# A change to a kernel

A Trainium2 kernel in raw Bass. Each change is traced through the code before it is run; then its result is given, and at the end why.

## The inputs

From the reference program:

~~~python
D_MODEL = 2048
BATCH = 1
SEQ = 256
DEPTH = 2
CHUNK = 64
QBLOCK = 128
N_A_LAYERS = DEPTH // 2
N_B_LAYERS = DEPTH - N_A_LAYERS
EXPAND = 2
W_A = EXPAND * D_MODEL
POOL_WINDOWS = (2, 4, 8, 16)
N_POOL_GROUPS = len(POOL_WINDOWS)
G_A = W_A // N_POOL_GROUPS
N_HEADS = 16
QK_NOPE = 128
QK_ROPE = 64
QK_HEAD = QK_NOPE + QK_ROPE
V_HEAD = 128
KV_LORA = 512
Q_LORA = 512
W_B = N_HEADS * V_HEAD
ROPE_THETA = 10000.0
EPS = 1e-6
DEPTH_2 = 1
HEAD_DIM = 64
A_HEADS = 16
A_KV_HEADS = 2
WINDOW = 128
BLOCK = 128
B_HEADS = 16
KV_RANK = 256
IDX_HEADS = 16
IDX_DIM = 64
TOPK_MAX = 256
NUM_BUCKETS = 32
MAX_DISTANCE = 128
D_FF = 5632
CONV_WIDTH = 3
NEG_INF = -1e30
IDX_SCALE = IDX_DIM ** -0.5 * IDX_HEADS ** -0.5
MIX_WIDTH = (A_HEADS + B_HEADS) * HEAD_DIM
A_Q = A_HEADS * HEAD_DIM
A_KV = A_KV_HEADS * HEAD_DIM
B_Q = B_HEADS * HEAD_DIM
I_Q = IDX_HEADS * IDX_DIM
IN_WIDTH = A_Q + 2 * A_KV + B_Q + KV_RANK + I_Q + IDX_DIM + IDX_HEADS
_drawn_inputs = setup_inputs
def setup_inputs(seed=0):
    out = dict(first_inputs(seed))
    for name, value in second_inputs(seed + 1).items():
        if name != "x":
            out[name + "_2"] = value
    return out
def setup_inputs(seed=0):
    import zlib
    import numpy as np
    out = dict(_drawn_inputs(seed))
    spreads = {}
    factors = {'a_norm_g': 3.294,
     'a_scale': 4.562,
     'kv_norm_g': 8.0,
     'kv_latent_g': 8.0,
     'k_norm_g': 8.0,
     'b_norm_g': 8.0,
     'b_q_latent_g': 8.0,
     'b_q_norm_g': 8.0,
     'norm_attn_2': 17.196,
     'attn_sinks_2': 64.0,
     'kv_norm_2': 64.0,
     'norm_ffn_2': 33.792,
     'conv_b_2': 62.104,
     'norm_final_2': 7.812,
     'b_mod_2': 3.54,
     'rel_bias_2': 8.0}
    for name, (base, spread) in spreads.items():
        noise = np.random.default_rng([zlib.crc32(name.encode()), seed]).standard_normal(out[name].shape)
        drawn = base * np.exp(spread * noise) if base else spread * noise
        out[name] = __import__('jax').numpy.asarray(drawn.astype(out[name].dtype))
    for name, factor in factors.items():
        out[name] = (out[name] * factor).astype(out[name].dtype)
    return out
~~~

## The kernel

This version passes the check below. Parts that the changes do not touch are left out, as marked.

~~~python
from contextlib import ExitStack
import numpy as np
import concourse.bass as bass
from concourse import mybir
F32 = mybir.dt.float32
F32R = mybir.dt.float32r
I32 = mybir.dt.int32
ALU = mybir.AluOpType
ACT = mybir.ActivationFunctionType
AX = mybir.AxisListType
P = 128
TOK = 256
HALVES = TOK // P
D = 2048
KD = D // P
# ... lines 16 to 22 left out
HEADS = 16
# ... lines 24 to 27 left out
HD = 64
TILES = HEADS * HD // P
# ... lines 30 to 34 left out
DFF = 5632
KF = DFF // P
FBLOCKS = DFF // 512
IDX_SCALE = HD ** -0.5 * HEADS ** -0.5
COL_QA, COL_KA, COL_VA, COL_QB, COL_C, COL_QI, COL_KW = 0, 1024, 1152, 1280, 2304, 2560, 3584
# ... lines 40 to 46 stand in the diff
SLAB_N = 512
SLAB = SLAB_K * SLAB_N
SC = P + TOK
V_A_NORM, V_A_SCALE, V_KV_NORM, V_KV_LAT, V_B_NORM, V_Q_LAT = 0, 16, 48, 64, 68, 84
V_NORM_ATTN, V_C, V_KV_NORM2, V_KN, V_QN, V_KR, V_QR, V_KRS, V_QRS = 88, 104, 120, 122, 123, 124, 125, 126, 127
V_BMOD, V_NORM_FFN, V_NORM_FIN, V_CONV, V_CONVB = 128, 224, 240, 256, 256 + 3 * KF
V_ROWS = V_CONVB + KF
# ... lines 54 to 88 left out
    cols, at = {}, 0
# ... lines 90 to 94 left out
LOW, MOD_AT, W_AT, MID, H_AT, FAR = 16512, 73824, 82048, 114816, 148288, 181056
MOD_RING = 3
MOD_RAW_AT = SB_END - MOD_RING * 4096
GROUP_AT = [0] + [40 + 56 * g for g in range(GROUPS)]
GATE_AT = [16, 72, 128, 168]
GATED_AT = [40, 96, 152, 192]
# ... lines 101 to 109 stand in the diff
        due = max(due, x + min(y - x, (n - a) * (y - x) // (b - a))) if n >= a else due
    return due
def pair_at(n):
    return PAIRS_AT + 8 * n
def is_query(k):
    return PAIRS_AT <= k < OUT_AT and (k - PAIRS_AT) % 8 in (2, 3)
def ff_at(i):
    return FF_AT + (16 + 24 * (i - 1) if i else 0)
class Count:
# ... lines 119 to 124 left out
    def total(self):
        return self.k
    def slot(self, ring):
        return self.k % ring
    def turn(self, ring, add=0):
        return self.k // ring + add
def two_block_kernel(nc, t, out, cols):
    fixed = ExitStack()
    with fixed:
        def home(start, end):
            at = [start]
            def sb(name, shape, dt=F32):
                tile = nc.alloc_sbuf_tensor_at(name, shape, dt, offset=at[0])
                at[0] += -(-4 * int(np.prod(shape[1:])) // 32) * 32
                assert at[0] <= end, (name, at[0], end)
                return tile
            return sb
        def sem(name):
            return fixed.enter_context(nc.semaphore(name))
# ... lines 144 to 146 left out
        tmp = [low(f"tmp{s}", [P, 4, TOK]) for s in range(2)]
        table = low("table", [P, cols["mask_rows"][0]])
        vec = low("vec", [P, V_ROWS])
        ones = low("ones", [P, TOK])
# ... lines 151 to 156 left out
        silu_c = low("silu_c", [P, KD])
# ... lines 158 to 165 left out
        x_inv = low("x_inv", [P, HALVES])
        warm = low("warm", [P, 1])
# ... lines 168 to 172 left out
        h_hi = h_sb("h_hi", [P, KD, TOK], F32R)
        h_lo = h_sb("h_lo", [P, KD, TOK], F32R)
# ... lines 175 to 179 left out
        acc = [fixed.enter_context(nc.psum_tensor(f"acc{s}", [P, 4, TOK], F32)) for s in range(2)]
        sums = fixed.enter_context(nc.psum_tensor("sums", [P, 2, 512], F32))
        side = fixed.enter_context(nc.psum_tensor("side", [P, 2, 512], F32))
# ... lines 183 to 190 left out
        rows = [mid(f"vec_rows{s}", [P, P]) for s in range(4)]
# ... lines 192 to 227 left out
        far = home(FAR + 16384, MOD_RAW_AT - 1024)
# ... lines 229 to 231 left out
        q_lo = far("q_lo", [P, 4, TOK], F32R)
        m_kinv = far("m_kinv", [P, 2 * TOK])
        mid = home(MID, H_AT)
# ... lines 235 to 241 stand in the diff
        ki_dup = sin
        ka_dup = far("ka_dup", [P, 2, TOK])
        va_tok = rms_inv[:, :].rearrange("p (h d) -> p h d", h=HALVES)
        wi_tok = far("wi_tok", [P, HALVES, HEADS])
        probT = [far(f"probT{s}", [P, 2, SC]) for s in range(2)]
        idx, idx_work = probT[0][:, 0, :], probT[1][:, 0, :]
        top8 = far("top8", [P, HALVES, 8])
        quota = far("quota", [P, HALVES])
# ... lines 250 to 261 left out
        y_tok = [mid(f"y_tok{m}", [P, HALVES, 512]) for m in range(4)]
# ... lines 263 to 265 left out
        raw_landed = [sem(f"raw_landed{s}") for s in range(RING)]
        hi_ready = sem("hi_ready")
        lo_ready = sem("lo_ready")
        slab_used = sem("slab_used")
        acc_taken = [sem(f"acc_taken{s}") for s in range(2)]
        ident_in, table_in, vec_in, rel_in, pos_in, bias_in, bias_out, sinks_in = map(sem, (
# ... lines 272 to 278 stand in the diff
        x_ready = sem("x_ready")
        x_squared, x_meaned, x_diag, x_spread = map(sem, ("x_squared", "x_meaned", "x_diag", "x_spread"))
        sq_added = sem("sq_added")
        sq_ready, sq_summed, std_ready, norm_ready, h_hi_ready, h_lo_ready = map(sem, (
            "sq_ready", "sq_summed", "std_ready", "norm_ready", "h_hi_ready", "h_lo_ready"))
        pool_ready, pool_hi_ready, pool_lo_ready = map(sem, ("pool_ready", "pool_hi_ready", "pool_lo_ready"))
        y_hi_ready, y_lo_ready = map(sem, ("y_hi_ready", "y_lo_ready"))
        csilu_ready, mod_summed, mod_ready = map(sem, ("csilu_ready", "mod_summed", "mod_ready"))
        mod_landed = [sem(f"mod_landed{s}") for s in range(MOD_RING)]
        lat_sq, lat_stat, lat_std, lat_norm, lat_hi_ready, lat_lo_ready = map(sem, (
            "lat_sq", "lat_stat", "lat_std", "lat_norm", "lat_hi_ready", "lat_lo_ready"))
        angle_ready, trig_ready, kr_ready, kr_done = map(sem, ("angle_ready", "trig_ready", "kr_ready", "kr_done"))
        m_ksq, m_sq, m_swapped, m_folded, gate_in, gate_ready, m_stat, m_std, m_recip, m_diag_ready, m_spread, m_kinv_ready, m_qk, m_score, m_max_ready, m_exp, m_prob_ready, \
            m_turned, m_turned_in, m_pv, m_out_ready, m_mix_hi, mix_lo = map(sem, (
                "m_ksq", "m_sq", "m_swapped", "m_folded", "gate_in", "gate_ready", "m_stat", "m_std", "m_recip", "m_diag_ready", "m_spread", "m_kinv_ready", "m_qk", "m_score", "m_max_ready",
                "m_exp", "m_prob_ready", "m_turned", "m_turned_in", "m_pv", "m_out_ready", "m_mix_hi", "mix_lo"))
        side_done, side_taken = map(sem, ("side_done", "side_taken"))
        idx_dots, idx_relu, idx_added = map(sem, ("idx_dots", "idx_relu", "idx_added"))
        att = []
        for kind in ("win", "sel"):
            att.append({n: sem(f"{kind}_{n}") for n in (
                "score", "max", "exp", "inv", "prob", "turned", "turned_in", "pv", "mix_hi", "mix_lo")})
        conv_silu_ready, f_hi_ready, f_lo_ready = map(sem, ("conv_silu_ready", "f_hi_ready", "f_lo_ready"))
        fin_ready, fin_turned, fin_inv = map(sem, ("fin_ready", "fin_turned", "fin_inv"))
        y_copied = sem("y_copied")
        y_scaled = [sem(f"y_scaled{m}") for m in range(4)]
        y_stored = sem("y_stored")
        dve_step = sem("dve_step")
        mod_used = sem("mod_used")
# ... lines 308 to 319 left out
        def _(sp):
            slabs, mod_loads = Count(), Count()
            def load_mod():
                while mod_loads.total() < MOD_RING or mod_loads.total() < min(6 * MOD_TILES, MOD_RING + mod_due(slabs.total() - RING - 1)):
                    n = mod_loads.total()
                    v, j, slot = n // MOD_TILES, n % MOD_TILES, n % MOD_RING
                    if n >= MOD_RING:
                        sp.wait_ge(mod_used, n + 1 - MOD_RING)
                    sp.dma_start(mod_raw[slot][:, :], t["w_mod_2"][0][(j // 2) * P:(j // 2 + 1) * P, bass.ds(v * D + (j % 2) * 1024, 1024)])\
                        .then_inc(mod_landed[slot], 16)
                    mod_loads.step()
            def load(src, k, n):
                sp.wait_ge(lo_ready, slabs.value(1))
# ... lines 333 to 337 left out
            def load_heads(src):
                sp.wait_ge(lo_ready, slabs.value(1))
# ... lines 340 to 360 left out
            def bias_load(kind, h):
                if h == 0:
# ... lines 363 to 365 left out
                    else:
                        sp.wait_ge(att[0]["max"], TILES)
# ... lines 368 to 384 left out
            def late_vectors():
                taps = t["conv_w_2"][0].rearrange("w (r c) -> (w r) c", c=P)
                sp.dma_start(rows[1][0:96, :], t["b_mod_2"][0].rearrange("(r c) -> r c", c=P)).then_inc(vec_in, 16)
                sp.dma_start(rows[1][96:112, :], t["norm_ffn_2"][0].rearrange("(r c) -> r c", c=P)).then_inc(vec_in, 16)
                sp.dma_start(rows[1][112:128, :], t["norm_final_2"].rearrange("(r c) -> r c", c=P)).then_inc(vec_in, 16)
                sp.dma_start(rows[2][:, :], taps[0:P, :]).then_inc(vec_in, 16)
                sp.dma_start(rows[3][0:3 * KF - P, :], taps[P:3 * KF, :]).then_inc(vec_in, 16)
                sp.dma_start(rows[3][3 * KF - P:4 * KF - P, :], t["conv_b_2"][0].rearrange("(r c) -> r c", c=P)).then_inc(vec_in, 16)
# ... lines 393 to 456 left out
            for i in range(FBLOCKS // 2):
                for a in range(2):
                    ff_up(i * 2 + (a + 1))
# ... lines 460 to 466 stand in the diff
        @block.gpsimd
        def _(gp):
            for row, swapped, g in ((V_KR, V_KRS, t["k_norm_g"]), (V_QR, V_QRS, t["b_q_norm_g"][0])):
                for rep in range(2):
                    gp.dma_start(rows[0][row:row + 1, rep * ROPE:(rep + 1) * ROPE], g[NOPE:QK].unsqueeze(0)).then_inc(rope_rows_in, 16)
                    for half in range(2):
                        lo = rep * ROPE + half * (ROPE // 2)
                        frm = NOPE + (1 - half) * (ROPE // 2)
                        gp.dma_start(rows[0][swapped:swapped + 1, lo:lo + ROPE // 2],
                                     g[frm:frm + ROPE // 2].unsqueeze(0)).then_inc(rope_rows_in, 16)
# ... lines 477 to 485 left out
            def scale(kind):
# ... lines 487 to 496 left out
        def _(act):
            slabs, done, macros, groups, lats = (Count() for _ in range(5))
            def split(n):
                for _ in range(n):
                    s = slabs.slot(RING)
                    act.wait_ge(raw_landed[s], slabs.turn(RING, 1) * 16)
                    act.wait_ge(slab_used, slabs.value(1))
# ... lines 504 to 510 left out
            def product(n):
                done.step(n)
                act.wait_ge(slab_used, done.value(RING))
                s = macros.slot(2)
                return s
            def taken(ins):
                ins.then_inc(acc_taken[macros.slot(2)], 1)
                macros.step()
            vec_src = [
                (0, V_A_NORM, 16, t["a_norm_g"][0]), (0, V_A_SCALE, 32, t["a_scale"][0]), (0, V_KV_NORM, 16, t["kv_norm_g"]),
# ... lines 521 to 528 stand in the diff
            def square(m, o):
                act.activation(o[:, :, :], xT[:, 4 * m:4 * m + 4, :], ACT.Square).then_inc(sq_ready, 1)
            def square_added(m):
                by = macros.total() - 4 + m
                act.wait_ge(acc_taken[by % 2], by // 2 + 2)
                if m >= 2:
                    act.wait_ge(sq_added, sq_adds.value(m - 1))
                square(m, tmp[min(m, 1)])
            def root():
                groups.step()
                act.wait_ge(sq_summed, groups.value())
                act.activation(rms_std[:, :], rms_sum, ACT.Sqrt, bias=eps[:, :], scale=1.0 / D).then_inc(std_ready, 1)
# ... lines 541 to 557 left out
            for m in range(4):
                act.wait_ge(x_in[m], 16)
                for half in range(HALVES):
                    o = flat(tmp[half][:, :, :]) if m < 2 else mod_acc[:, half * 1024:(half + 1) * 1024]
                    last = act.activation(o[:, m % 2 * 512:(m % 2 + 1) * 512], x_tok[:, half, m * 512:(m + 1) * 512],
                                          ACT.Square, accum_out=x_sq[:, half, m:m + 1])
                last.then_inc(x_squared, 1)
            split(1)
# ... lines 566 to 577 stand in the diff
            def pooled_hi(q):
                pools.step()
                act.wait_ge(pool_ready, pools.value())
                act.activation(pool_hi[:, 4 * q:4 * q + 4, :], tmp[q][:, :, :], ACT.Copy).then_inc(pool_hi_ready, 1)
            def gate_silu(q):
                s = product(8)
                taken(act.activation(gate_a[:, 4 * q:4 * q + 4, :], acc[s][:, :, :], ACT.Silu))
            def y_split(g, q):
                done.step(4)
                act.wait_ge(acc_taken[macros.slot(2)], macros.turn(2, 2))
                macros.step()
                hi = y_two[g == 2][0]
                act.activation(hi[:, 4 * q:4 * q + 4, :], tmp[q][:, :, :], ACT.Copy).then_inc(y_hi_ready, 1)
# ... lines 591 to 627 left out
            def after_taken():
                act.wait_ge(acc_taken[macros.slot(2)], macros.turn(2, 2))
# ... lines 630 to 634 left out
            def latent_root(k):
                act.wait_ge(lat_stat, lats.value())
                act.activation(rms_std[:, :], lat_sum, ACT.Sqrt, bias=eps[:, :], scale=1.0 / (k * P)).then_inc(lat_std, 1)
            def latent_hi(a, hi, k):
                act.wait_ge(lat_norm, lats.value())
                act.activation(hi[:, :, :], a[:, 0:k, :], ACT.Copy).then_inc(lat_hi_ready, 1)
# ... lines 641 to 674 left out
            def m_stage_k(slot):
# ... lines 676 to 679 left out
                act.activation(tmp[0][:, 0:2, :], acc[s][:, 0:2, :], ACT.Square).then_inc(m_ksq, 1)
            def m_stage_q():
# ... lines 682 to 684 left out
                act.activation(qr_sq[:, :], acc[s][:, 2, :], ACT.Square).then_inc(m_sq, 1)
                return s
            def m_swap(s):
                act.wait_ge(m_qk, pairs.value(1))
                swap_halves(qr_swap, (acc[s][0:ROPE, 2, :], acc[s][ROPE:P, 2, :])).then_inc(m_swapped, 1)
                pairs.step()
            def m_roots():
                act.wait_ge(m_stat, pairs.value())
                act.activation(m_root[:, :], m_squares, ACT.Sqrt, bias=eps[:, :], scale=1.0 / QK).then_inc(m_std, 1)
# ... lines 694 to 698 left out
            def m_turn_in():
                act.wait_ge(m_turned, heads.value())
                act.activation(m_probT[:, :, :], sums[:, :, 0:SC], ACT.Copy).then_inc(m_turned_in, 1)
            def m_spread_in():
                act.wait_ge(m_spread, pairs.value())
                act.activation(m_kinv[:, :], sums[:, 1, :], ACT.Copy, scale=QK ** -0.5).then_inc(m_kinv_ready, 1)
            def m_silu(p):
                act.wait_ge(gate_in, p + 2)
                act.activation(gate_b[:, 2 * p:2 * p + 4, :], gate_b[:, 2 * p:2 * p + 4, :], ACT.Silu).then_inc(gate_ready, 1)
            def m_hi(p, n=1):
                act.wait_ge(m_out_ready, p + n)
                c = slice(2 * p, 2 * (p + n))
                act.activation(h_hi[:, c, :], gate_b[:, c, :], ACT.Copy).then_inc(m_mix_hi, 1)
# ... lines 712 to 750 left out
            split_to(OUT_AT + 9)
            m_exps()
            split_to(OUT_AT + 11)
            m_turn_in()
            split_to(OUT_AT + 14)
            m_hi(PAIRS - 1)
            done.step(32)
# ... lines 758 to 765 stand in the diff
            def take_proj(m):
                s = product(8)
                taken(act.activation(proj[:, 4 * m:4 * m + 4, :], acc[s][:, :, :], ACT.Copy))
            def attention_step(kind, q, at):
                sm = att[kind]
                if 0 <= q - 2:
# ... lines 772 to 774 left out
                    act.activation(o, sums[:, 0, 0:TOK], ACT.Copy).then_inc(sm["mix_hi"], 1)
                split_to(at + 4)
                if 0 <= q - 1 < TILES:
                    p = q - 1
                    act.wait_ge(sm["turned"], p + 1)
                    act.activation(probT[p % 2][:, :, :], sums[:, :, 0:SC], ACT.Copy).then_inc(sm["turned_in"], 1)
# ... lines 781 to 806 left out
            for p in range(TILES):
# ... lines 808 to 811 left out
                act.activation(prob[p % AHEAD][:, :, :], side[:, :, 0:SC], ACT.Relu).then_inc(idx_relu, 1)
                if p == 3:
                    take_proj(4)
                    act.wait_ge(acc_taken[(macros.total() - 1) % 2], (macros.total() - 1) // 2 + 2)
                    act.activation(tmp[0][:, 0:2, :], proj[:, T_C:T_C + 2, :], ACT.Square).then_inc(lat_sq, 1)
# ... lines 817 to 822 left out
            act.wait_ge(att[0]["mix_hi"], TILES)
            for u in range(2):
                act.activation(h_hi[:, 4 * u:4 * u + 4, :], proj[:, 4 * u:4 * u + 4, :], ACT.Copy).then_inc(win_split, 1)
# ... lines 826 to 835 left out
            split_to(SEL_AT + 3)
            for q in range(TILES + 2):
                attention_step(1, q, SEL_AT + 2 * q)
                if q <= TILES:
                    split_to(SEL_AT + 2 * q + 5)
            done.step(16)
# ... lines 842 to 849 stand in the diff
            def ff_u():
                act.wait_ge(acc_taken[macros.slot(2)], macros.turn(2, 2))
                macros.step()
                act.activation(conv_silu[:, :, :], conv[:, :, :], ACT.Silu).then_inc(conv_silu_ready, 1)
            def ff_g(a):
                act.wait_ge(acc_taken[macros.slot(2)], macros.turn(2, 2))
                macros.step()
                act.activation(f_hi[a][:, :, :], f_raw[:, :, :], ACT.Copy).then_inc(f_hi_ready, 1)
# ... lines 858 to 870 left out
            act.activation(y_tok[0][:, :, :], side[:, :, :], ACT.Copy).then_inc(y_copied, 1)
            square_added(3)
            act.wait_ge(fin_turned, 2)
            act.activation(y_tok[1][:, :, :], side[:, :, :], ACT.Copy).then_inc(y_copied, 1)
            groups.step()
            act.wait_ge(sq_summed, groups.value())
            act.activation(x_ms[:, :], sums[:, 0, 0:HALVES], ACT.Sqrt, bias=eps[:, :], scale=1.0 / D).then_inc(std_ready, 1)
            act.wait_ge(fin_turned, 3)
            act.wait_ge(fin_inv, 1)
# ... lines 880 to 885 stand in the diff
            dve.sem_inc(lo_ready, RING)
            for s in acc_taken:
                dve.sem_inc(s, 1)
            for s in (mod_ready, m_qk):
# ... lines 890 to 895 left out
            def mod_tiles():
                while mod_at.total() < mod_due(slabs.total()):
                    n, j = mod_at.total(), mod_at.slot(MOD_TILES)
                    x, o = mod_raw[n % MOD_RING], mod_acc[:, j % 2 * 1024:(j % 2 + 1) * 1024]
                    dve.wait_ge(mod_landed[n % MOD_RING], mod_at.turn(MOD_RING, 1) * 16)
# ... lines 901 to 909 left out
            def split(n):
                for _ in range(n):
                    s = slabs.slot(RING)
                    dve.wait_ge(hi_ready, slabs.value(1))
# ... lines 914 to 925 left out
            def taken(ins):
                ins.then_inc(acc_taken[macros.slot(2)], 1)
# ... lines 928 to 932 left out
            for m in range(4):
                dve.wait_ge(x_turned, m + 1)
                dve.tensor_copy(xT[:, 4 * m:4 * m + 4, :], acc[m % 2][:, :, :]).then_inc(x_ready, 1)
# ... lines 936 to 942 left out
                last = dve.tensor_scalar(rms_std[:, half * P:(half + 1) * P], tab("ident"), x_inv[:, half:half + 1], None, ALU.mult)
# ... lines 944 to 972 left out
            def norm(first, gain, shift=None, inv=rms_inv[:, :]):
# ... lines 974 to 976 left out
                for j in range(KD // 2):
                    low(j)
                    if j + 2 < KD // 2:
                        scaled(j + 2)
            sq_adds, squares = Count(), Count()
            def add_squares(m):
                if m >= 2:
                    dve.wait_ge(sq_added, sq_adds.value())
                dve.wait_ge(sq_ready, squares.value(m + 1))
# ... lines 986 to 992 stand in the diff
            scaled, low = norm_parts(0, lambda c: col(V_A_NORM + c), inv=rms_sum)
            scaled(0)
            scaled(1)
            for j in range(KD // 2):
                low(j)
                split(1)
# ... lines 999 to 1004 stand in the diff
                    taken(dve.tensor_tensor(xT[:, bass.ds(m, 4), :], acc[s][:, :, :], xT[:, bass.ds(m, 4), :], ALU.add))
                else:
                    for n in range(4):
                        x = flat(xT[:, bass.ds(m + n, 1), :])
                        last = dve.scalar_tensor_tensor(x, acc[s][:, n, :], mod[:, scale, bass.ds(m + n, 1)], x, ALU.mult, ALU.add)
                    taken(last)
            mods = Count()
            def take_mod(v):
                mods.step()
                dve.wait_ge(mod_summed, mods.value())
                m = flat(mod[:, bass.ds(v, 1), :])
                dve.tensor_tensor(m, mod_cols, vec[:, bass.ds(v * KD + V_BMOD, KD)], ALU.add).then_inc(mod_ready, 1)
            dve.wait_ge(table_in, 16)
            dve.wait_ge(csilu_ready, 1)
            pools, ys = Count(), Count()
            def split_to(n):
                split(n - slabs.total())
            def pool(g, q):
# ... lines 1023 to 1031 left out
                dve.scalar_tensor_tensor(tmp[q][:, :, :], tmp[q][:, :, :], tab("rwindow", g, g + 1),
                                         acc[s][:, :, :], ALU.mult, ALU.subtract).then_inc(acc_taken[s], 1)
                dve.wait_ge(acc_taken[s], macros.turn(2, 2))
                macros.step()
                dve.tensor_copy(tmp[q][:, :, 0:PAD], first16[:, :, :]).then_inc(pool_ready, 1)
            def pooled_lo(q):
# ... lines 1038 to 1040 left out
                dve.tensor_tensor(pool_lo[:, c, :], tmp[q][:, :, :], f32(pool_hi[:, c, :]), ALU.subtract).then_inc(pool_lo_ready, 1)
# ... lines 1042 to 1047 left out
            def y_low(g, q):
# ... lines 1049 to 1052 left out
                dve.tensor_tensor(lo[:, c, :], tmp[q][:, :, :], f32(hi[:, c, :]), ALU.subtract).then_inc(y_lo_ready, 1)
# ... lines 1054 to 1071 left out
            def gated(g):
                at = GATED_AT[g]
                split_to(at)
                for _ in range(2):
                    done.step(8)
                    dve.wait_ge(acc_taken[macros.slot(2)], macros.turn(2, 2))
# ... lines 1078 to 1109 left out
            def added():
                by = macros.total() - 1
                dve.wait_ge(acc_taken[by % 2], by // 2 + 2)
# ... lines 1113 to 1168 left out
            dve.tensor_copy(lines[:, :], side[0:2 * HEADS, 1, 0:SC]).then_inc(line_ready, 1)
# ... lines 1170 to 1172 left out
            def take_gates(p):
# ... lines 1174 to 1176 left out
                dve.wait_ge(acc_taken[(macros.total() - 1) % 2], (macros.total() - 1) // 2 + 2)
# ... lines 1178 to 1182 left out
            def m_take_q(slot):
# ... lines 1184 to 1189 left out
                dve.tensor_tensor(qr[slot][:, :], qr[slot][:, :], qr_swap[:, :], ALU.add).then_inc(m_qk, 1)
# ... lines 1191 to 1227 left out
            def m_low(p, n=1):
# ... lines 1229 to 1231 left out
                dve.tensor_tensor(h_lo[:, c, :], gate_b[:, c, :], f32(h_hi[:, c, :]), ALU.subtract).then_inc(mix_lo, 1)
            for n in range(PAIRS):
# ... lines 1234 to 1257 left out
                if n == 5:
                    take_mod(3)
            split_to(OUT_AT + 7)
            m_low(PAIRS - 2)
            split_to(OUT_AT + 8)
            m_soft()
            split_to(OUT_AT + 10)
            m_scale()
            split_to(OUT_AT + 14)
# ... lines 1267 to 1278 stand in the diff
            dve.wait_ge(mod_ready, 6)
            dve.scalar_tensor_tensor(gain2[:, :], mod[:, 4, :], 1.0, col(V_NORM_FFN, KD), ALU.add, ALU.mult)
            done.step(58 + 4)
# ... lines 1282 to 1306 left out
            def mix_low(kind, p):
# ... lines 1308 to 1310 left out
                dve.tensor_tensor(h_lo[:, c, :], sums[:, 0, 0:TOK], f32(h_hi[:, c, :]), ALU.subtract).then_inc(sm["mix_lo"], 1)
            def windows_low(u):
                dve.wait_ge(win_split, u + 1)
                c = slice(4 * u, 4 * u + 4)
                dve.tensor_tensor(h_lo[:, c, :], proj[:, c, :], f32(h_hi[:, c, :]), ALU.subtract).then_inc(att[0]["mix_lo"], 1)
# ... lines 1316 to 1326 left out
            dve.tensor_copy(flat(va_tok), side[:, 1, 0:TOK]).then_inc(side_taken, 1)
# ... lines 1328 to 1341 left out
            for p in range(TILES):
                dve.wait_ge(idx_relu, p + 1)
# ... lines 1344 to 1354 left out
            latent_low(tmp[1], 2, lat_hi, lat_lo)
            link(dve.tensor_copy(idx_work[:, :], idx[:, :]))
            for r in range(TOPK // 8):
                for half, c in halves:
                    last = dve.max(top8[:, half, :], idx_work[:, c])
                link(last)
                if r < TOPK // 8 - 1:
                    for half, c in halves:
# ... lines 1363 to 1370 stand in the diff
            for half, c in halves:
                thr = top8[:, half, 7:8]
                dve.tensor_scalar(idx_work[:, c], idx[:, c], thr, None, ALU.is_gt)
                last = dve.tensor_scalar(equal[:, c], idx[:, c], thr, None, ALU.is_equal)
            link(last)
            for half, c in halves:
                dve.tensor_reduce(quota[:, half:half + 1], idx_work[:, c], AX.X, ALU.add)
                last = dve.tensor_tensor_scan(cum[:, c], ones[:, 0:c.stop - c.start], equal[:, c], 0.0, ALU.mult, ALU.add)
# ... lines 1379 to 1385 left out
            split_to(SEL_AT + 3)
            dve.wait_ge(bias_in, 16 * 2 * HEADS)
            for q in range(TILES + 2):
                attention_step(1, q, SEL_AT + 2 * q)
                if q % 2 == 0 and q < TILES:
                    add_product(4, 2 * q, scale=2)
# ... lines 1392 to 1405 stand in the diff
                s = product(8)
                def tap(w, n):
                    return col(V_CONV + w * KF + i * 4 + n)
                for n in range(4):
                    last = dve.tensor_scalar(conv[:, n, :], acc[s][:, n, :], tap(2, n), col(V_CONVB + i * 4 + n), ALU.mult, ALU.add)
                link(last)
                for n in range(4):
                    last = dve.scalar_tensor_tensor(conv[:, n, 1:TOK], acc[s][:, n, 0:TOK - 1], tap(1, n), conv[:, n, 1:TOK], ALU.mult, ALU.add)
# ... lines 1414 to 1424 left out
            for i in range(FBLOCKS):
# ... lines 1426 to 1430 left out
                ff_low(i % 2)
                if i:
# ... lines 1433 to 1441 stand in the diff
                    last = dve.tensor_scalar(x_gained[m][:, n, :], xT[:, 4 * m + n, :], col(V_NORM_FIN + 4 * m + n), None, ALU.mult)
                last.then_inc(fin_ready, 1)
                if m in (1, 2):
                    add_squares(m)
            norms.step()
# ... lines 1447 to 1457 stand in the diff
            last.then_inc(y_scaled[3], 1)
        @block.tensor
        def _(pe):
            slabs, macros, groups, h_groups, lats = (Count() for _ in range(5))
            pe.sem_inc(slab_used, RING)
            pe.sem_inc(m_pv, 2)
            ident = tab("ident")
            def mm(o, lhsT, rhs, start=False, stop=False):
                return pe.matmul(o, lhsT, rhs, start=start, stop=stop, skip_group_check=True)
            def w_slot(k, n):
# ... lines 1468 to 1470 left out
                pe.wait_ge(lo_ready, slabs.value(RING + 1))
                return hi, lo
            def set_free():
                s = macros.slot(2)
                pe.wait_ge(acc_taken[s], macros.turn(2, 1))
                macros.step()
                return s
            def gemm(n_slabs, x_hi, x_lo, tiles, k=SLAB_K, n=SLAB_N, before=None, x0=0, between=None, a=None, parts=None):
                if a is None:
                    a = acc[set_free()]
                for s in parts or range(n_slabs):
                    w = slabs.slot(RING)
                    hi = w_hi[w][:, 0:k * n].rearrange("p (k n) -> p k n", k=k)
                    lo = w_lo[w][:, 0:k * n].rearrange("p (k n) -> p k n", k=k)
                    if before:
                        before(s)
                    pe.wait_ge(hi_ready, slabs.value(1))
                    for i, (c0, rows) in enumerate(tiles):
                        for kk in range(k):
                            x = s * k + kk + x0
                            first = s == 0 and kk == 0 and i % 2 == 0
                            mm(a[0:rows, i, :], hi[:, kk, c0:c0 + rows], x_hi[:, x, :], start=first)
                            mm(a[0:rows, i, :], hi[:, kk, c0:c0 + rows], x_lo[:, x, :])
                        if between:
                            between(s)
                    pe.wait_ge(lo_ready, slabs.value(RING + 1))
                    for i, (c0, rows) in enumerate(tiles):
                        for kk in range(k):
                            x = s * k + kk + x0
                            end = s == n_slabs - 1 and kk == k - 1 and (i % 2 == 1 or i == len(tiles) - 1)
                            last = mm(a[0:rows, i, :], lo[:, kk, c0:c0 + rows], x_hi[:, x, :], stop=end)
                    last.then_inc(slab_used, 1)
# ... lines 1503 to 1519 stand in the diff
                def before(s):
                    pe.wait_ge(h_lo_ready, base + s + 1)
                return before
            pe.wait_ge(ident_in, 16)
            for m in range(4):
# ... lines 1525 to 1527 left out
                for n in range(4):
                    for half in range(HALVES):
# ... lines 1530 to 1543 stand in the diff
                pe.wait_ge(mod_used, mods.value() * MOD_TILES)
                if mods.total() > 1:
                    pe.wait_ge(mod_ready, mods.value())
                for n in range(KD):
                    last = mm(mod_cols[:, n:n + 1], mod_acc[:, n * P:(n + 1) * P], ones[:, 0:1], start=n == 0, stop=n == KD - 1)
                last.then_inc(mod_summed, 1)
            def mod_columns(per=1, guard=None):
                mods.step()
                at = Count()
                def between(s):
                    for _ in range(per):
                        n = at.total()
                        if n == KD:
                            return
                        if n == 0:
                            pe.wait_ge(mod_used, mods.value() * MOD_TILES)
                            pe.wait_ge(mod_ready, mods.value())
                            if guard:
                                guard()
                        last = mm(mod_cols[:, n:n + 1], mod_acc[:, n * P:(n + 1) * P], ones[:, 0:1], start=n == 0, stop=n == KD - 1)
                        if n == KD - 1:
                            last.then_inc(mod_summed, 1)
                        at.step()
                return between
# ... lines 1568 to 1574 left out
            def pool_out(g, sums_at=None):
                hi, lo = y_two[g == 2]
                for m in range(4):
                    gemm(4, hi, lo, four, before=gated, between=mod_columns() if m == sums_at else None)
                ys.step(2)
# ... lines 1580 to 1585 stand in the diff
                    gemm(8, h_hi, h_lo, four)
                for m in range(2):
                    gemm(4, pool_hi, pool_lo, four, before=pooled)
# ... lines 1589 to 1591 left out
            gemm(8, hk_hi, hk_lo, four, before=h_ready(8))
# ... lines 1593 to 1605 left out
            mm(side[0:2 * HEADS, 1, 0:SC], rel[0:CAUSAL_ROW + 1, :], tab("onehot", rows=CAUSAL_ROW + 1), start=True, stop=True).then_inc(line_sum, 1)
# ... lines 1607 to 1648 left out
            def turn(o, pr):
                for e in range(2):
                    for b in range(3):
                        c = slice(b * P, (b + 1) * P)
                        last = pe.transpose(o[:, e, c], pr[:, e, c], ident)
                return last
# ... lines 1655 to 1658 left out
            def m_turn():
                pe.wait_ge(m_prob_ready, heads.value())
                turn(sums, m_prob).then_inc(m_turned, 1)
# ... lines 1662 to 1679 left out
            def m_spreads():
                pe.wait_ge(m_diag_ready, pairs.value())
                mm(sums[:, 1, :], ones[:, 0:P], m_diag[:, :], start=True, stop=True).then_inc(m_spread, 1)
                heads.step()
            def stages(n):
                def before(s):
# ... lines 1686 to 1720 left out
            a0 = gemm(8, h_hi, h_lo, four, before=mixed_first, parts=range(7))
            a1 = gemm(8, h_hi, h_lo, four, before=mixed_second, parts=range(7))
            gemm(8, h_hi, h_lo, four, before=mixed_first, a=a0, parts=(7,))
# ... lines 1724 to 1731 stand in the diff
                        d = slice(e * HD, (e + 1) * HD)
                        last = mm(o[:, e, lo:lo + n], q[d, lo:lo + P], k[d, 0:n], start=lo == 0, stop=lo == P)
                return last
            def scores(kind, p):
                if p >= 1:
                    pe.wait_ge(att[kind]["max"], p)
                q, k = (proj[:, p, :], ka_dup[:, p // 4, :]) if kind == 0 else (proj[:, T_QB + p, :], kb[:, p, :])
                tile_scores(side, q, k).then_inc(att[kind]["score"], 1)
            def turned(kind, p):
# ... lines 1741 to 1744 left out
                turn(sums, prob[p % AHEAD]).then_inc(sm["turned"], 1)
# ... lines 1746 to 1764 left out
            def dup_keys():
                by = macros.total() - 2
                pe.wait_ge(acc_taken[by % 2], by // 2 + 2)
                pe.wait_ge(mod_ready, 6)
# ... lines 1769 to 1774 left out
            def index_keys():
                by = macros.total() - 2
                pe.wait_ge(acc_taken[by % 2], by // 2 + 2)
                pe.wait_ge(att[0]["max"], TILES)
# ... lines 1779 to 1783 left out
            def index_dots(p):
                if p == 0:
                    pe.wait_ge(side_taken, 2)
                else:
                    pe.wait_ge(idx_relu, p)
                tile_scores(side, proj[:, T_QI + p, :], ki_dup).then_inc(idx_dots, 1)
            def mixing(s):
# ... lines 1791 to 1796 left out
                if 0 <= k - WIN_AT < 2 * TILES + 3:
                    attention_step(0, k - WIN_AT)
                if k == KEYS_AT:
                    index_keys()
                if 0 <= k - DOTS_AT < TILES:
                    index_dots(k - DOTS_AT)
# ... lines 1803 to 1825 stand in the diff
                hi, lo = w_slot(1, SLAB)
                for i in range(TILES):
                    if r == 0 and i == 4:
                        sets.append(set_free())
                    o = acc[sets[i // 4]][:, i % 4, :]
                    c = slice(i * P, (i + 1) * P)
                    mm(o, hi[:, 0, c], lat_hi[:, r, :], start=r == 0 and i % 2 == 0)
# ... lines 1833 to 1856 left out
            def selected(s):
                mixing(s)
                pe.wait_ge(att[1]["mix_lo"], 2 * s + 2)
            a0 = gemm(4, h_hi, h_lo, four, x0=TILES, before=selected, parts=(0, 1))
            a1 = gemm(4, h_hi, h_lo, four, x0=TILES, before=selected, parts=(0, 1))
            for part in (2, 3):
                for a in (a0, a1):
# ... lines 1864 to 1870 stand in the diff
                    gemm(8, h_hi, h_lo, four, before=before)
            def ff_down(a):
                ffs.step()
                pe.wait_ge(f_lo_ready, ffs.value())
                for m in range(4):
                    gemm(2, f_hi[a], f_lo[a], four)
# ... lines 1877 to 1899 left out
            pe.wait_ge(y_copied, 1)
# ... lines 1901 to 1905 left out
            token_squares(tmp[1], False, True).then_inc(sq_summed, 1)
# ... lines 1907 to 1924 left out
~~~

## The check

Each version is built for the chip and then run in the instruction-level simulator with its race detector on. The run must end, and the outputs must be finite and agree with the reference within bounds. A version can fail by a data race, a semaphore race, a deadlock, NaN or inf, wrong values, a read of memory that it has not written, or a refusal by the build. The simulator fills memory that was never written with NaN and refuses most reads of bytes that still belong to an earlier tile.

## Change 1, to the kernel above

~~~diff
--- before.py
+++ after.py
@@ -40,7 +40,7 @@
 KW = HD + HEADS
 T_KA, T_VA, T_QB, T_C, T_QI = COL_KA // P, COL_VA // P, COL_QB // P, COL_C // P, COL_QI // P
 PROJ = COL_KW // P
-N_VEC = 17
+N_FIRST, N_LATE = 11, 6
 RING = 4
 AHEAD = 3
 SLAB_K = 2
@@ -101,9 +101,9 @@
 MOD_TILES = 2 * KD
 KV_AT, GATES_AT, PAIRS_AT, OUT_AT, IN2_AT, MIX_AT, FF_AT = 224, 241, 245, 305, 337, 399, 431
 LINES_AT, BIAS_STORE_AT, BIAS_LOAD_AT, BIAS_NEXT_AT = 250, 257, 327, 390
-DUP_AT, WIN_AT, KEYS_AT, DOTS_AT, LAT_AT, MOD_COLS_AT, SEL_AT = 363, 365, 382, 384, 389, 393, 403
+DUP_AT, WIN_AT, KEYS_AT, DOTS_AT, LAT_AT, SEL_AT = 363, 365, 382, 384, 389, 403
 MOD_PACE = ((16, 0), (62, 32), (74, 32), (122, 64), (134, 64), (188, 96), (202, 96), (214, 104), (241, 104), (285, 128),
-            (294, 128), (314, 148), (324, 148), (336, 160), (341, 160), (361, 179), (384, 192))
+            (294, 128), (314, 148), (324, 148), (336, 160), (341, 160), (363, 176), (385, 186), (396, 192))
 def mod_due(n):
     due = 0
     for (a, x), (b, y) in zip(MOD_PACE, MOD_PACE[1:]):
@@ -235,7 +235,7 @@
         proj = mid("proj", [P, PROJ, TOK])
         lat_hi = mid("lat_hi", [P, 2, TOK], F32R)
         lat_lo = mid("lat_lo", [P, 2, TOK], F32R)
-        kb = home(MOD_AT, W_AT)("kb", [P, TILES, TOK])
+        kb = proj[:, T_QI:T_QI + TILES, :]
         far = home(FAR, MOD_RAW_AT)
         bias = far("bias", [P, HEADS, TOK])
         kiwi = far("kiwi", [KW, TOK])
@@ -272,7 +272,7 @@
             "ident_in", "table_in", "vec_in", "rel_in", "pos_in", "bias_in", "bias_out", "sinks_in"))
         lines_out = sem("lines_out")
         win_split = sem("win_split")
-        rope_rows_in = sem("rope_rows_in")
+        rope_rows_in, first_in = sem("rope_rows_in"), sem("first_in")
         x_in = [sem(f"x_in{m}") for m in range(4)]
         const_set, x_turned, vec_turned, vec_ready, line_sum, line_ready = map(sem, (
             "const_set", "x_turned", "vec_turned", "vec_ready", "line_sum", "line_ready"))
@@ -460,7 +460,7 @@
                     ff_down(i * 2 + a)
             ff_down(FBLOCKS - 1)
             out_v = out[0].rearrange("(h p) d -> p h d", p=P)
-            for m in range(4):
+            for m in (0, 2, 3, 1):
                 sp.wait_ge(y_scaled[m], 1)
                 sp.dma_start(out_v[:, :, m * 512:(m + 1) * 512], y_tok[m][:, :, :]).then_inc(y_stored, 16)
             sp.wait_ge(y_stored, 64)
@@ -521,8 +521,9 @@
                 (0, V_KV_LAT, 4, t["kv_latent_g"]), (0, V_B_NORM, 16, t["b_norm_g"][0]), (0, V_Q_LAT, 4, t["b_q_latent_g"][0]),
                 (0, V_NORM_ATTN, 16, t["norm_attn_2"][0]), (0, V_C, 16, t["c_2"][0]), (0, V_KV_NORM2, 2, t["kv_norm_2"][0]),
                 (0, V_KN, 1, t["k_norm_g"][0:NOPE]), (0, V_QN, 1, t["b_q_norm_g"][0, 0:NOPE])]
+            assert len(vec_src) == N_FIRST
             for r, at, n, v in vec_src:
-                act.dma_start(rows[r][at:at + n, :], v.rearrange("(r c) -> r c", c=P)).then_inc(vec_in, 16)
+                act.dma_start(rows[r][at:at + n, :], v.rearrange("(r c) -> r c", c=P)).then_inc(first_in, 16)
             def sqrt_table():
                 act.activation(warm[:, :], eps[:, :], ACT.Sqrt)
             sq_adds = Count()
@@ -566,12 +567,12 @@
             act.wait_ge(x_meaned, 1)
             act.activation(x_ms[:, :], x_ms[:, :], ACT.Sqrt, bias=eps[:, :], scale=1.0 / D).then_inc(std_ready, 1)
             split(RING - 1)
-            act.wait_ge(vec_ready, 1)
-            act.activation(silu_c[:, :], vec[:, V_C:V_C + KD], ACT.Silu).then_inc(csilu_ready, 1)
             for j in range(KD // 2):
                 h_part(j)
                 if j >= 3:
                     split(1)
+            act.wait_ge(vec_ready, 1)
+            act.activation(silu_c[:, :], vec[:, V_C:V_C + KD], ACT.Silu).then_inc(csilu_ready, 1)
             pools = Count()
             def split_to(n):
                 split(n - slabs.total())
@@ -758,8 +759,9 @@
             macros.step(4)
             sqrt_table()
             for m in range(4):
-                split_to(OUT_AT + (20, 21, 29, 36)[m])
+                split_to(OUT_AT + (20, 21, 29, 33)[m])
                 square_added(m)
+            split_to(OUT_AT + 36)
             sq_adds.step(2)
             root()
             h_split(0)
@@ -842,8 +844,9 @@
             macros.step(4)
             sqrt_table()
             for m in range(4):
-                split_to(MIX_AT + (28, 29, 33, 36)[m])
+                split_to(MIX_AT + (28, 29, 33, 34)[m])
                 square_added(m)
+            split_to(MIX_AT + 36)
             sq_adds.step(2)
             root()
             h_split(3)
@@ -880,6 +883,10 @@
             for half in range(HALVES):
                 last = act.activation(y_tok[2][:, half, :], acc_banks[macros.slot(2)][:, half, :], ACT.Copy, scale=x_inv[:, half:half + 1])
             last.then_inc(y_scaled[2], 1)
+            act.wait_ge(y_copied, 2)
+            for half in range(HALVES):
+                last = act.activation(y_tok[1][:, half, :], y_tok[1][:, half, :], ACT.Copy, scale=x_inv[:, half:half + 1])
+            last.then_inc(y_scaled[1], 1)
         @block.vector
         def _(dve):
             slabs, done, macros, norms, lats, steps = (Count() for _ in range(6))
@@ -986,7 +993,7 @@
                 sq_adds.step()
                 dve.tensor_tensor(tmp[0][:, :, :], tmp[0][:, :, :], tmp[1][:, :, :], ALU.add).then_inc(sq_added, 1)
             dve.wait_ge(vec_turned, 1)
-            dve.tensor_copy(vec[:, :], side[:, 0, 0:V_ROWS]).then_inc(vec_ready, 1)
+            dve.tensor_copy(vec[:, 0:P], side[:, 0, 0:P]).then_inc(vec_ready, 1)
             norms.step()
             dve.wait_ge(vec_ready, 1)
             dve.wait_ge(x_spread, 1)
@@ -999,6 +1006,8 @@
                 if j + 2 < KD // 2:
                     scaled(j + 2)
             link(dve.memset(csum[:, :, 0:PAD], 0.0))
+            dve.wait_ge(vec_turned, 2)
+            dve.tensor_copy(vec[:, P:V_ROWS], side[:, 1, 0:V_ROWS - P]).then_inc(vec_ready, 1)
             def add_product(n_slabs, m, scale=None):
                 s = product(n_slabs)
                 if scale is None:
@@ -1267,12 +1276,13 @@
             m_gate(PAIRS - 1)
             m_low(PAIRS - 1)
             for m in range(4):
-                split_to(OUT_AT + (19, 20, 28, 36)[m])
+                split_to(OUT_AT + (19, 20, 28, 33)[m])
                 add_product((15, 1, 8, 8)[m], 4 * m)
                 if m in (1, 2):
                     split(2)
                     add_squares(m)
             squares.step(4)
+            split_to(OUT_AT + 36)
             norm_root()
             norm(24, lambda c: gain1[:, c:c + 1], shift=0)
             take_mod(4)
@@ -1363,8 +1373,6 @@
                         last = dve.match_replace(idx_work[:, c], top8[:, half, :], idx_work[:, c], -3e38)
                     link(last)
                 split(1)
-                if r == 1:
-                    take_mod(5)
                 if r in (3, 4):
                     windows_low(r - 3)
             cum, equal = prob[0][:, 0, :], prob[0][:, 1, :]
@@ -1392,14 +1400,17 @@
                 if q <= TILES:
                     split_to(SEL_AT + 2 * q + 5)
             for m in range(4):
-                split_to(MIX_AT + (27, 28, 32, 36)[m])
+                split_to(MIX_AT + (27, 28, 32, 33)[m])
                 add_product((7, 1, 4, 4)[m], 4 * m, scale=2)
                 if m in (1, 2):
                     split(2)
                     add_squares(m)
             squares.step(4)
+            split_to(MIX_AT + 36)
             norm_root()
             norm(32, lambda c: gain2[:, c:c + 1], shift=3)
+            take_mod(5)
+            dve.wait_ge(mod_ready, 7)
             ffs = Count()
             def ff_conv(i):
                 ffs.step()
@@ -1433,9 +1444,9 @@
                     for m in range(4):
                         split_to(ff_at(i) + 22 + 2 * m)
                         add_product(2, 4 * m, scale=5)
-            split_to(FF_AT + 24 * FBLOCKS)
             dve.wait_ge(f_lo_ready, FBLOCKS)
             for m in range(4):
+                split_to(FF_AT + 24 * FBLOCKS - (2, 0, 0, 0)[m])
                 add_product(2, 4 * m, scale=5)
                 added()
                 for n in range(4):
@@ -1447,11 +1458,10 @@
             dve.wait_ge(std_ready, norms.value())
             dve.reciprocal(x_inv[:, :], x_ms[:, :]).then_inc(fin_inv, 1)
             dve.wait_ge(fin_inv, 1)
-            for m in range(2):
-                dve.wait_ge(y_copied, m + 1)
-                for half in range(HALVES):
-                    last = dve.tensor_scalar(y_tok[m][:, half, :], y_tok[m][:, half, :], x_inv[:, half:half + 1], None, ALU.mult)
-                last.then_inc(y_scaled[m], 1)
+            dve.wait_ge(y_copied, 1)
+            for half in range(HALVES):
+                last = dve.tensor_scalar(y_tok[0][:, half, :], y_tok[0][:, half, :], x_inv[:, half:half + 1], None, ALU.mult)
+            last.then_inc(y_scaled[0], 1)
             dve.wait_ge(fin_turned, 4)
             for half in range(HALVES):
                 last = dve.tensor_scalar(y_tok[3][:, half, :], acc_banks[(macros.total() + 1) % 2][:, half, :], x_inv[:, half:half + 1], None, ALU.mult)
@@ -1503,17 +1513,23 @@
                     slabs.step()
                 return a
             four = [(i * P, P) for i in range(4)]
+            def warm_up(n):
+                o = acc[macros.slot(2)][:, 0, :]
+                pe.wait_ge(acc_taken[macros.slot(2)], macros.turn(2, 1))
+                for _ in range(n):
+                    mm(o, ones[:, 0:P], ones[:, :], start=True, stop=True)
             def sum_squares(k_tiles, o, x, first, end):
                 for n in range(k_tiles):
                     last = mm(o, ones[:, 0:P], x[:, n, :], start=first and n == 0, stop=end and n == k_tiles - 1)
                 return last
             squares, sq_adds = Count(), Count()
-            def norm_sums(buffers, adds):
+            def norm_sums(buffers, adds, warm=0):
                 squares.step(4)
                 sq_adds.step(adds)
                 pe.wait_ge(sq_added, sq_adds.value())
                 for b in buffers[:-1]:
                     sum_squares(4, rms_sum, b, True, False)
+                warm_up(warm)
                 pe.wait_ge(sq_ready, squares.value())
                 sum_squares(4, rms_sum, buffers[-1], len(buffers) == 1, True).then_inc(sq_summed, 1)
             def h_ready(base):
@@ -1530,14 +1546,19 @@
                         c = (4 * m + n) * P
                         last = pe.transpose(acc[m % 2][:, n, half * P:(half + 1) * P], x_tok[:, half, c:c + P], ident)
                 last.then_inc(x_turned, 1)
-            pe.wait_ge(vec_in, 16 * N_VEC)
+            pe.wait_ge(first_in, 16 * N_FIRST)
             pe.wait_ge(rope_rows_in, 16 * 12)
-            for r, n in enumerate((P, P, P, V_ROWS - 3 * P)):
-                last = pe.transpose(side[:, 0, r * P:r * P + n], rows[r][0:n, :], ident[0:n, 0:n])
-            last.then_inc(vec_turned, 1)
+            pe.transpose(side[:, 0, 0:P], rows[0][:, :], ident).then_inc(vec_turned, 1)
             pe.wait_ge(const_set, 1)
             pe.wait_ge(x_diag, 1)
             mm(rms_sum, ones[:, 0:P], rms_std[:, :], start=True, stop=True).then_inc(x_spread, 1)
+            warm_up(7)
+            def late_vectors():
+                pe.wait_ge(vec_in, 16 * N_LATE)
+                pe.wait_ge(vec_ready, 1)
+                for r, n in ((1, P), (2, P), (3, V_ROWS - 3 * P)):
+                    last = pe.transpose(side[:, 1, (r - 1) * P:(r - 1) * P + n], rows[r][0:n, :], ident[0:n, 0:n])
+                last.then_inc(vec_turned, 1)
             mods = Count()
             def mod_sum():
                 mods.step()
@@ -1580,6 +1601,8 @@
             for g in range(GROUPS):
                 for m in range(2):
                     gemm(8, h_hi, h_lo, four, before=h_ready(0))
+                    if g == 0 and m == 0:
+                        late_vectors()
                 if 0 < g < GROUPS - 1:
                     pool_out(g - 1, sums_at=2)
                 for m in range(2):
@@ -1724,8 +1747,9 @@
             gemm(8, h_hi, h_lo, four, a=a1, parts=(7,))
             for m in range(2, 4):
                 gemm(8, h_hi, h_lo, four)
-            norm_sums(tmp, 2)
+            norm_sums(tmp, 2, warm=6)
             mod_sum()
+            warm_up(5)
             def tile_scores(o, q, k):
                 for lo, n in ((0, P), (P, TOK)):
                     for e in range(2):
@@ -1803,23 +1827,17 @@
                 if k == LAT_AT:
                     latent_sum(tmp[0], 2)
                 if k == SEL_AT:
-                    pe.wait_ge(mod_ready, 7)
+                    pe.wait_ge(idx_relu, TILES)
                     pe.wait_ge(lat_std, 3)
                 if 0 <= k - SEL_AT < 2 * TILES + 3:
                     attention_step(1, k - SEL_AT)
-            def index_read():
-                pe.wait_ge(idx_relu, TILES)
-            columns = mod_columns(4, index_read)
-            def columns_at(s):
-                if slabs.total() == MOD_COLS_AT:
-                    columns(s)
             for m in range(3):
                 gemm(8, h_hi, h_lo, four, before=h_ready(24))
             for m in range(2):
                 gemm(8, h_hi, h_lo, four, before=mixing)
             gemm(2, h_hi, h_lo, [(0, KW)], k=8, n=KW, before=mixing)
-            gemm(8, h_hi, h_lo, four, before=mixing)
-            gemm(8, h_hi, h_lo, four, before=mixing, between=columns_at)
+            for m in range(2):
+                gemm(8, h_hi, h_lo, four, before=mixing)
             pe.wait_ge(lat_lo_ready, 3)
             sets = [set_free()]
             for r in range(2):
@@ -1864,7 +1882,9 @@
                     gemm(4, h_hi, h_lo, four, x0=TILES, before=selected, a=a, parts=(part,))
             for m in range(2, 4):
                 gemm(4, h_hi, h_lo, four, x0=TILES)
-            norm_sums(tmp, 2)
+            norm_sums(tmp, 2, warm=6)
+            mod_sum()
+            warm_up(5)
             ffs = Count()
             def ff_up(before=None):
                 for m in range(2):
~~~

### Trace

1. Hunks in order.
 - Constants: `N_VEC` becomes `N_FIRST, N_LATE = 11, 6`; `MOD_COLS_AT` goes; `MOD_PACE` ends at (396, 192).
 - `kb` becomes `proj[:, T_QI:T_QI + TILES, :]`; semaphore `first_in` is new.
 - SP stores in order 0, 2, 3, 1.
 - ACT: first vectors increment `first_in`; silu_c moves after the `h_part` loop; `square_added(3)` comes earlier (33 and 34); ACT scales y_tok[1].
 - DVE: vec is copied in two parts from side banks 0 and 1; `split_to` counts change; `take_mod(5)` moves after `norm(32)`; the final loop splits later.
 - PE: `warm_up` on acc; `late_vectors`; `mod_sum()` for value 5 after the MIX norm; the SEL_AT wait changes.

2. First vectors. `vec_src` has 3+3+3+2 = 11 entries, so `first_in` reaches 176 = 16*11. Row counts are 16+32+16+4+16+4+16+16+2+1+1 = 124; the rope DMAs number 2*2*3 = 12 and fill rows 124 to 127. rows[0] is full before its transpose.

3. Late vectors. SP issues 6 DMAs on `vec_in`, and PE waits for 96. V_ROWS = 256+132+44 = 432; widths are 128, 128 and 48, and rows[3] holds 4+44 = 48 rows. DVE copies side[:, 1, 0:304] to vec[:, 128:432], which fits one bank.

4. Can this handshake hang? PE reaches `late_vectors` after 8 slabs. ACT has split 1+3+5 = 9 before Silu, whose `vec_ready` wait needs only 1. DVE runs 8 loop splits plus perhaps up to RING earlier ones. With 4 earlier ones its last slab needs hi_ready 12, and ACT then needs slab_used 12 = 4+8, which gemm 1 supplies without `vec_turned`. Silu waits for nothing later, so ACT goes on splitting. No cycle appears.

5. Are rows[1..3] overwritten before the late transposes? Pool outputs come from DVE after `dve.wait_ge(vec_turned, 2)`; `pooled_hi` waits `pool_ready`; `gate_silu` waits for later PE slabs. The csum memset comes before that wait, and csum's address is in left-out lines. This stays unseen; nothing printed shows an overlap.

6. Who reads vec above column 128? `take_mod` reads V_BMOD after `mod_summed`, and PE reached that through `mod_used`, which DVE increments after the copy. That chain passes through another engine, so the same-engine stale read the Trainium skill describes for VectorE does not arise. The next side writer for mod columns also waits `mod_used`. V_C = 104 lies in the first part, as ACT needs.

7. silu_c is later. DVE waits `csilu_ready` before `split_to` begins; `mod_due(n)` is 0 up to slab 16, and DVE has split at most about 12. No mod tile reads it early.

8. First `warm_up(7)`: acc[0] was the target of the x transposes, and `acc_taken[0]` is already 1 from the start. Could DVE still be reading acc[0] for xT? PE has passed `x_diag`, which DVE produces after all four copies in its FIFO. `const_set` covers ones. The next gemm's start at i = 0 clears the bank's bits, and i = 1 then overwrites; stale sums do not enter. The PSUM page of the Trainium skill describes that clearing as covering the whole 2 KiB bank on the written quadrants.

9. Warm-ups at the norms: each waits `acc_taken[slot] >= turn+1`, the condition of `set_free`. In `norm_sums` that is the take of product m = 2, which DVE makes without needing more from PE. rms_sum belongs to another bank, so its open accumulation survives.

10. Squares at OUT. Product 3 ends at slab 337; DVE has split 338 and ACT 338. ACT's `square_added(3)` waits for DVE's take and second `sq_added`; DVE's `add_squares(2)` needs the third `sq_ready` of this round, made before. Both then go to 341, and ACT needs slab_used 341 = 337+4, reached.

11. Squares at MIX. DVE m = 2: `split_to(431)`, take, `split(2)` to 433. That needs hi 433; ACT is at 432, passes `square_added(2)` on the take already made, then splits to 433. `split_to(432)` on DVE becomes `range(-1)`, empty. Product 3 needs 431 slabs, already split. It closes by the counts.

12. MOD_PACE. New slopes are 16/22, 10/22 and 6/11 per slab, below the old maximum, and SP runs ahead by three tiles plus `mod_due`. Tile 160 is first due after slab 341, where DVE has done `take_mod(4)`. By 435 all 192 tiles are used, so PE's wait `mod_used` 192 is met.

13. Value 5. `mod_ready` starts at 1; after `take_mod(4)` it is 6, which PE's `mod_sum` for value 5 waits for. DVE's `take_mod(5)` makes 7 and then waits for 7. The first reader of mod[:, 5] is `add_product(..., scale=5)` in the FF part, later. `norm(32)` uses values 3 and 4 only. mod_acc was fully shared with kb (8192 of 8224 bytes), which has moved, so the longer life meets no printed neighbour there; later DVE work follows the take.

14. kb in proj: T_QI = 20, PROJ = 28, exactly eight tiles. The old readers are `index_dots` at slabs 384 to 391. kb's matmuls start after slab 395 in PE order, and whoever stores kb must await them. MATMULs complete in program order, so the query reads have ended. The store and its wait are in left-out lines; a hidden wait for `mod_ready` 7 there would hang, but none is printed. Window tiles 0 to 7 and T_QB 10 to 17 are disjoint.

15. The removed PE waits at SEL_AT: `mod_ready` 7 protected side from the mod columns, which are no longer in flight, and its guard `idx_relu` is now waited directly. For the late `mod_sum`, the selected attention has finished: `selected` waited `mix_lo`, which follows every reading of its scores.

16. Final part. DVE's m = 0 needs slab 689 and has split 693; m = 1 brings 695. Whether x_gained[0] shares a raw slot of slabs 693 or 694 is left out. ACT awaits its own `y_copied` 2 before scaling y_tok[1] in place, after `fin_inv`; the same `ACT.Copy` with `scale=x_inv` already serves y_tok[2]. DVE handles y_tok[0] and y_tok[3], and each `y_scaled[m]` has one increment that SP awaits.

17. Weighing. No printed line yields a fault. The riskiest new access is the kb store over the index queries, closed by the order of `index_dots` before kb's `mm(o, hi[:, 0, c], lat_hi[:, r, :], ...)`. Remaining doubt lies in hidden addresses, rows against csum first. The version is expected to pass.

Verdict before the run: it passes the check (chance of passing: 81 in 100).

### Result

The version passed the check. It also gave the right result on a Trainium2 chip.

## Why change 1 passed

A near version deadlocked:

~~~text
DeadlockException: Deadlock detected!
simulate(): machine quiescent with 41 timeline(s) still parked — deadlock:
  Core 0: DVE waits for ACT, ACT waits for DVE.
  Core 0: DVE is stuck at I-7728 (TensorTensor, kernel.py:925): hi_rea
~~~

From that version to this one:

~~~diff
--- before.py
+++ after.py
@@ -845,5 +845,5 @@
             sqrt_table()
             for m in range(4):
-                split_to(MIX_AT + (28, 29, 33, 33)[m])
+                split_to(MIX_AT + (28, 29, 33, 34)[m])
                 square_added(m)
             split_to(MIX_AT + 36)
~~~

A tight place is the pair of schedules at the end of the MIX product. DVE uses `split_to(MIX_AT + (27, 28, 32, 33)[m])`. With `MIX_AT` = 399 it splits to 431, takes product 2, and runs `split(2)` to reach 433. For m = 3, `split_to` of 432 adds nothing. So DVE takes product 3 only after `dve.wait_ge(hi_ready, slabs.value(1))` has been met for slab 433.

ACT makes that hi part. It splits to 432 for m = 2, and `(28, 29, 33, 34)[m]` brings it to 433 before `square_added(3)`, whose `act.wait_ge(acc_taken[by % 2], by // 2 + 2)` awaits DVE's take of product 3. The wait therefore comes after the hi part that DVE needs.

In the near version the last number is 33. ACT stays at 432 and waits for product 3, while DVE waits for hi part 433. The message says this: DVE waits for ACT, ACT waits for DVE, and DVE is stuck on `hi_rea`, cut short but `hi_ready`. The exact slab is likely, since the message does not print it.

The rule comes from the code: ACT must have split at least as many slabs as DVE before it waits for DVE's take. The OUT schedule keeps it with 338 on both engines. The chip result covers this version; the near version's deadlock on a chip is not run.

The trace in hindsight. Step 11 decided it: it found DVE at 433 by `split(2)`, the empty later `split_to(432)`, and ACT's own split to 433 before the wait. Step 10 made the same check at OUT, with 338 and 338. Steps 5, 9, 13, 14, 15 and 16 rested partly on left-out lines: the address of csum, the banks of rms_sum and the mod columns, the place of mod_acc, the kb store and its wait, and the slot of x_gained[0]. The pass settles those doubts for the checked run, and the right chip result agrees, though it proves no address or bank by itself.

To carry over. When a change lowers the slab counts at which two engines split around a shared product, add up the real totals, extra `split(2)` calls included, and check that the engine making the hi part has reached the other's total before it waits for the other's take.
